# A change to a kernel

A Trainium2 kernel in Tile. Each change is traced through the code before it is run; then its result is given, and at the end why.

## The inputs

From the reference program:

~~~python
D_MODEL = 1024
BATCH = 1
SEQ = 256
DEPTH = 2
GRID_W = 64
CTX_LEN = 256
HEAD_DIM = 64
DIFF_HEADS = 4
DIFF_V_DIM = 2 * HEAD_DIM
WIN_Q_HEADS = 8
WIN_KV_HEADS = 2
WINDOW = 128
WIN_BLOCK = 128
Q_BLOCK = 128
ROPE_BASE = 10000.0
DIFF_QK_W = DIFF_HEADS * 2 * HEAD_DIM
DIFF_VW = DIFF_HEADS * DIFF_V_DIM
WIN_Q_W = WIN_Q_HEADS * HEAD_DIM
WIN_KV_W = WIN_KV_HEADS * HEAD_DIM
Q_W = DIFF_QK_W + WIN_Q_W
KV_W = DIFF_QK_W + DIFF_VW + 2 * WIN_KV_W
ATTN_PROJ_W = Q_W + KV_W
MIX_W = DIFF_VW + WIN_Q_W
HYENA_ORDER = 2
SHORT_CONV = 3
FILTER_EMB = 33
FILTER_HID = 64
FILTER_OUT_SCALE = 0.05
DECAY_TARGET = 1e-2
FAST_DECAY_PCT = 0.3
SLOW_DECAY_PCT = 1.5
N_EXPERTS = 16
N_GROUPS = 4
EXPERTS_PER_GROUP = N_EXPERTS // N_GROUPS
TOP_K = 2
EXPERT_FF = 1024
MOE_BLOCK = 128
LN_EPS = 1e-5
DEEPNORM_ALPHA = (2 * DEPTH) ** 0.25
DEEPNORM_BETA = (8 * DEPTH) ** -0.25
NEG_INF = -1e30
kernel_name = 'hybrid_diffattn_wingqa_hyena_groupmoe'
~~~

The reference program's inputs, by name, type and shape:

~~~text
x: float32 [1, 256, 1024]
c: float32 [1, 1024]
ctx: float32 [1, 256, 1024]
c_ctx: float32 [1024]
mod_w: float32 [2, 1024, 6144]
mod_b: float32 [2, 6144]
ln_g: float32 [2, 2, 1024]
ln_b: float32 [2, 2, 1024]
attn_w_in: float32 [1, 1024, 2304]
attn_lambda: float32 [1, 4, 64]
attn_subln_g: float32 [1, 128]
attn_sink: float32 [1, 8]
attn_w_out: float32 [1, 1024, 1024]
hy_w_in: float32 [1, 1024, 3072]
hy_conv_w: float32 [1, 3, 3072]
hy_conv_b: float32 [1, 3072]
hy_ffn_w_in: float32 [1, 33, 64]
hy_ffn_w_hid: float32 [1, 2, 64, 64]
hy_ffn_b: float32 [1, 3, 64]
hy_sin_freq: float32 [1, 3, 64]
hy_ffn_w_out: float32 [1, 64, 4096]
hy_skip: float32 [1, 2, 1024]
hy_w_out: float32 [1, 1024, 1024]
router_w: float32 [1024, 16]
router_bias: float32 [16]
exp_w_gate: float32 [2, 16, 1024, 1024]
exp_w_up: float32 [2, 16, 1024, 1024]
exp_w_down: float32 [2, 16, 1024, 1024]
~~~

## The kernel

This version passes the check below. Parts that the changes do not touch are left out, as marked.

~~~python
import math
from contextlib import ExitStack
import concourse.bass as bass
import concourse.tile as tile
from concourse import mybir
F32 = mybir.dt.float32
F32R = mybir.dt.float32r
BF16 = mybir.dt.bfloat16
I32 = mybir.dt.int32
AF = mybir.ActivationFunctionType
ALU = mybir.AluOpType
AX = mybir.AxisListType
ET = mybir.EngineType
PSUM = bass.MemoryType.PSUM
DRAM = bass.MemoryType.DRAM
N, D, NE, FF = 256, 1024, 16, 1024
KC = D // 128
ALPHA = 4 ** 0.25
EPS = 1e-5
LAM_INIT = 0.8 - 0.6 * math.exp(0.0)
NEG = -1e30
# ... lines 22 to 30 stand in the diff
MOD_DVE = {(1, 0), (2, 0), (2, 1), (3, 0)}
# ... lines 32 to 43 stand in the diff
IOTAS = [32, 64, 128]
MAGIC = 12582912.0
C_HI = 6.28125
C_LO = 2 * math.pi - 6.28125
PI_F = 3.1415925
OI = 0
# ... lines 50 to 57 left out
def emit(tc, I, O):
# ... lines 59 to 61 left out
    with es:
        cp = es.enter_context(tc.tile_pool(name="cp", bufs=1))
# ... lines 64 to 66 left out
        dram = es.enter_context(tc.tile_pool(name="dram", bufs=1, space=DRAM))
# ... lines 68 to 75 left out
        def mbank(i=None):
# ... lines 77 to 79 left out
            return miscp.tile([128, 512], F32, name=f"mis{i}", tag=f"mis{i}")
        slots = {"turn": RING - 1, "more": 0}
        def wtile(i=None):
            if i is None:
                slots["turn"] = (slots["turn"] + 1) % (RING + slots["more"])
                i = slots["turn"] - RING
            if i < 0:
                return ring.tile([128, 2048], F32, name="w", tag="w")
            return slots["pool"].tile([128, 2048], F32, name=f"w{i}", tag=f"w{i}")
# ... lines 89 to 101 stand in the diff
            n = 1
            for s in shape:
                n *= s
            v = t[:, :n]
            if len(shape) == 2:
                v = v.rearrange("p (a b) -> p a b", a=shape[0])
            if cond is None:
                sp.dma_start(out=v, in_=src)
            else:
                sp.dma_start(out=v, in_=src, cond=cond)
            return v
        def r_(ap):
            return ap.bitcast(F32R)
        def split(v, hi, lo, eng=None):
            act.activation(r_(hi), v, AF.Copy)
            (eng or dve).tensor_tensor(out=r_(lo), in0=v, in1=hi, op=ALU.subtract)
        flip = [0]
        def evac(out, in_, eng=None):
            if eng is None:
                flip[0] ^= 1
                eng = "a" if flip[0] else "v"
            if eng == "a":
                act.activation(out, in_, AF.Copy)
            else:
                dve.tensor_copy(out, in_)
        blob = cp.tile([128, BKEEP], F32, name="blob")
        ident = blob[:, OI:OI + 128]
# ... lines 129 to 137 left out
        xs = cp.tile([128, 2, D], F32, name="xs")
# ... lines 139 to 153 left out
        def setup(ip):
# ... lines 155 to 198 left out
            lp = ip.tile([128, 2, 64], F32, name="lp")
# ... lines 200 to 206 left out
        mdram = dram.tile([2, 4, 8, 128], F32, name="mdram")
# ... lines 208 to 235 left out
        sums = {}
        def mod_fin(l, s, bank):
# ... lines 238 to 246 left out
            if s == 2:
                g2 = mcol(l, 5)
# ... lines 249 to 260 left out
        def mod_first():
            for h in range(2):
                bank = abank()
                for i in range(4):
# ... lines 265 to 268 left out
                    for k in range(2):
                        for v in range(2):
                            j = 2 * k + v
                            pe.matmul(bank[32 * j:32 * j + 32, :], cz[:, 2 * i + k, :], w[:, k, v], start=(i == 0), stop=(i == 3),
                                      tile_position=(0, 32 * j))
# ... lines 274 to 304 left out
        def ln_core(r, xn, e=0, halves=1):
            mv, rs = ln_stats(r, e)
            w_ = D // halves
            for h in range(halves):
                s_ = slice(w_ * h, w_ * h + w_)
                dve.tensor_scalar(out=xn[:, s_], in0=r[:, s_], scalar1=mv[:, 0:1], scalar2=rs, op0=ALU.subtract, op1=ALU.mult)
        def transpose_affine(dstT, xn, sc, sh, t, bank=mbank):
# ... lines 312 to 329 left out
        def out_weights(src):
            return [load(src[256 * i:256 * i + 256, :].rearrange("(k p) n -> p k n", p=128), [2, 1024]) for i in range(4)]
        def stage_h2():
            return hp.tile([128, 2, D], F32, name="h2", tag="h2")
        def mixer_tail(l, stage, mixT, wout, R):
            g1b, G2, B2 = (mod_bc(stage, l, v, nm, sp) for v, nm in enumerate(("g1b", "G2", "B2")))
# ... lines 336 to 342 stand in the diff
            dve.memset(rws, 0.0)
            dve.tensor_tensor(out=rws[:, :, 0:16], in0=rw, in1=ca[:, :, None].to_broadcast([128, KC, NE]), op=ALU.mult)
            lcol = stage.tile([128, 1], F32, name="lcol", tag="lcol")
            dve.memset(lcol, 0.0)
            for kc in range(KC):
                pe.matmul(lg[0:16, 256:257], rw[:, kc, :], cb[:, kc:kc + 1], start=(kc == 0), stop=(kc == KC - 1))
            dve.tensor_copy(lcol[0:16, :], lg[0:16, 256:257])
            def project(t, banks, kh):
                for kc, hf in kh:
# ... lines 352 to 354 left out
            def normalize(t, banks):
                r = rr_[t]
                for hf in range(2):
                    s_ = slice(512 * hf, 512 * hf + 512)
# ... lines 359 to 361 left out
                ln_core(r, xs[:, t, :], halves=2)
            def logits(t, engs):
                for c0 in range(0, KC, 4):
                    tb = mbank()
                    for dc in range(c0, c0 + 4):
                        pe.transpose(tb[:, 128 * (dc - c0):128 * (dc - c0) + 128], xs[:, t, 128 * dc:128 * dc + 128], ident)
                    evac(xnT[:, c0:c0 + 4, 128 * t:128 * t + 128], tb.rearrange("p (a b) -> p a b", a=4), engs[c0 // 4])
                for c0 in range(0, KC, 4):
# ... lines 370 to 376 stand in the diff
                pool.tensor_tensor(out=h2[:, t, :], in0=xs[:, t, :], in1=G2, op=ALU.mult)
                return pool.tensor_tensor(out=h2[:, t, :], in0=h2[:, t, :], in1=B2, op=ALU.add).ins
            rr_ = [stage.tile([128, D], F32, name=f"lnr{t}", tag=f"lnr{t}") for t in range(2)]
            lng, lnb = (row_bc(stage, I[nm][l, 0:1, :], nm, sp) for nm in ("ln_g", "ln_b"))
            prj = [[abank(), abank()] for _ in range(2)]
            project(0, prj[0], [(kc, hf) for kc in range(KC) for hf in range(2)])
            normalize(0, prj[0])
            h2_ops(0)
            m = project(1, prj[1], [(kc, hf) for hf in range(2) for kc in range(KC)])
# ... lines 386 to 393 left out
            with tc.issue_after(last):
                for t in range(2):
                    pool.tensor_tensor(out=xs[:, t, :], in0=xs[:, t, :], in1=lng, op=ALU.mult)
                    pool.tensor_tensor(out=xs[:, t, :], in0=xs[:, t, :], in1=lnb, op=ALU.add)
            def T(name, shape):
                return stage.tile(shape, F32, name=name, tag=name, bufs=1)
            mx = T("r_mx", [128, 2])
            dve.tensor_reduce(out=mx, in_=lg[:, 0:32].rearrange("p (t e) -> p t e", t=2), axis=AX.X, op=ALU.max, negate=True)
            e_ = rp.tile([128, 2, 16], F32, name="r_e", tag="r_e", bufs=1)
# ... lines 403 to 408 stand in the diff
            for t in range(2):
                dve.scalar_tensor_tensor(out=se[:, t, :], in0=e_[:, t, :], scalar=rsum[:, t:t + 1], in1=rb, op0=ALU.mult, op1=ALU.add)
            s4 = se.rearrange("p t (g a b) -> p t g a b", g=4, a=2)
            hi, ps = T("r_hi", [128, 2, 4, 2]), T("r_ps", [128, 2, 4, 2])
            hh, pm = T("r_hh", [128, 2, 4]), T("r_pm", [128, 2, 4])
            dve.tensor_tensor(out=hi, in0=s4[:, :, :, :, 0], in1=s4[:, :, :, :, 1], op=ALU.max)
            dve.tensor_tensor(out=ps, in0=s4[:, :, :, :, 0], in1=s4[:, :, :, :, 1], op=ALU.add)
            dve.tensor_tensor(out=hh, in0=hi[:, :, :, 0], in1=hi[:, :, :, 1], op=ALU.add)
# ... lines 417 to 447 left out
            ws = rp.tile([128, 2], F32, name="r_ws", tag="r_ws", bufs=1)
# ... lines 449 to 455 left out
                dve.tensor_tensor(out=R["wt"], in0=sc, in1=ws[:, :, None].to_broadcast([128, 2, 16]), op=ALU.mult)
            def permute(mp):
# ... lines 458 to 463 left out
                dve.tensor_scalar(out=R["ints"][:, 0], in0=ki, scalar1=4, scalar2=511, op0=ALU.arith_shift_right, op1=ALU.bitwise_and)
                dve.tensor_scalar(out=R["ints"][:, 1], in0=ki, scalar1=15, scalar2=15, op0=ALU.bitwise_and, op1=ALU.bitwise_xor)
# ... lines 466 to 468 left out
                num = mp.tile([128, 16], F32, name="s_num", tag="s_num", bufs=1)
                dve.tensor_copy(num, R["ints"][:, 1])
                dve.tensor_tensor(out=Q, in0=num[:, :, None].to_broadcast([128, 16, 16]), in1=i16[:, None, :].to_broadcast([128, 16, 16]),
                                  op=ALU.is_equal)
                for nm in ("rank", "wt"):
                    dve.tensor_tensor(out=big, in0=R[nm][:, :, None, :].to_broadcast([128, 2, 16, 16]),
                                      in1=Q[:, None].to_broadcast([128, 2, 16, 16]), op=ALU.mult)
# ... lines 476 to 485 stand in the diff
                ts.append(load(src(nm, i), [2, 1024], cond, len(ts) if new else None))
                if len(ts) == most:
                    break
            return ts
        def hots(mp, tb_, base, S, between=None):
# ... lines 491 to 497 stand in the diff
                dve.tensor_scalar(out=rb_, in0=rank[:, :, 0], scalar1=-float(base), scalar2=None, op0=ALU.add)
                rk = [rb_[:, t:t + 1] for t in range(2)]
            for t in range(2):
                dve.tensor_scalar(out=Pu[:, t, :], in0=io[:, 0:S], scalar1=rk[t], scalar2=None, op0=ALU.is_equal)
            if between:
                between()
            for t in range(2):
                dve.tensor_scalar(out=Pw[:, t, :], in0=io, scalar1=rk[t], scalar2=wt[:, t],
                                  op0=ALU.is_equal, op1=ALU.mult)
            return Pu, Pw
# ... lines 508 to 519 stand in the diff
                G = 128 // S
                nn = D // G
                gb = turn_mis(E)
                for t in range(2):
                    for j in range(G):
                        pe.matmul(gb[S * j:S * j + S, 0:nn], Pu[:, t, :], E["h2"][:, t, nn * j:nn * j + nn],
                                  start=(t == 0), stop=(t == 1), tile_position=(0, S * j))
                evac(xg[:, 0:nn], gb[:, 0:nn], "v")
                tb = turn_mis(E)
                nb = nn // 128
                for b in range(nb):
                    pe.transpose(tb[:, 128 * b:128 * b + 128], xg[:, 128 * b:128 * b + 128], ident)
                evac(xeT.rearrange("p (j b) s -> p b j s", b=nb), tb[:, 0:nn].rearrange("p (b j s) -> p b j s", b=nb, s=S), "v")
            else:
                for c0 in range(0, KC, 4):
                    gb = turn_mis(E)
                    for dc in range(c0, c0 + 4):
# ... lines 537 to 543 stand in the diff
            evac(PT, tb[:, 0:N], "v")
# ... lines 545 to 612 stand in the diff
                fl = dict(start=(kc == 0), stop=(kc == KC - 1))
                for (base, S) in sw:
                    xeT = xe_of(E, base, S)
                    G = 128 // S
                    nn = 1024 // G
                    for m in range(2):
                        w = E["w"][2 * i + m][:, k, :]
                        if S == 128:
                            for hf in range(2):
                                pe.matmul(A[base][2 * m + hf], xeT[:, kc, :], w[:, 512 * hf:512 * hf + 512], **fl)
                        else:
                            for j in range(G):
                                pe.matmul(A[base][m][S * j:S * j + S, 0:nn], xeT[:, kc, :], w[:, nn * j:nn * j + nn],
                                          tile_position=(0, S * j), **fl)
# ... lines 627 to 651 stand in the diff
                touch_silu()
            sw, bank = CL[cls], E["bank"] + E["mis"]
            A = {base: bank[4 * bi:4 * bi + (4 if S == 128 else 2)] for bi, (base, S) in enumerate(sw)}
            i0, i1 = 4 * part // parts, 4 * (part + 1) // parts
# ... lines 656 to 733 stand in the diff
                    return (R["rank"][:, :, 0:1], R["wt"][:, :, 0:1]) if p == 0 else (R["rankP"][:, :, rnk(p):rnk(p) + 1], R["wtP"][:, :, rnk(p):rnk(p) + 1])
                def branch(n, cls, run, sure=False):
                    if cls == [32] and not sure:
                        with tc.If(n > 0):
                            run(32)
                    elif len(cls) == 1:
                        run(cls[0])
                    else:
                        k = 2 if len(cls) > 3 else 1
                        with tc.If(n <= cls[k - 1]) as a:
                            branch(n, cls[:k], run, sure)
# ... lines 745 to 764 stand in the diff
                    xg[p] = mp.tile([128, 256], F32, name="xge", tag="xge", bufs=1), mp.tile([128, 2, 128], F32, name="Pwe", tag="Pwe", bufs=1)
                    gb = turn_mis(E)
                    for t in range(2):
                        dve.tensor_scalar(out=Pu[:, t, :], in0=iot[32][:, 0:32], scalar1=rank[:, t], scalar2=None, op0=ALU.is_equal)
                        for j in range(4):
                            pe.matmul(gb[32 * j:32 * j + 32, 0:256], Pu[:, t, :], h2[:, t, 256 * j:256 * j + 256],
                                      start=(t == 0), stop=(t == 1), tile_position=(0, 32 * j))
                    for t in range(2):
                        dve.tensor_scalar(out=xg[p][1][:, t, :], in0=iot[32], scalar1=rank[:, t], scalar2=wt[:, t], op0=ALU.is_equal, op1=ALU.mult)
                    evac(xg[p][0], gb[:, 0:256], "v")
                def gather_b(p, E, eng="v"):
                    nxt[p] = mp.tile([128, 1024], F32, name="xe0", tag="xe0", bufs=1)
                    tb = turn_mis(E)
                    for b in range(2):
                        pe.transpose(tb[:, 128 * b:128 * b + 128], xg[p][0][:, 128 * b:128 * b + 128], ident)
                    evac(nxt[p][:, 0:256].rearrange("p (j b s) -> p b j s", b=2, s=32), tb[:, 0:256].rearrange("p (b j s) -> p b j s", b=2, s=32), eng)
                def gather_c(p, E):
# ... lines 782 to 797 stand in the diff
                    if p == 0:
# ... lines 799 to 822 stand in the diff
                            gather_b(p + 1, E)
# ... lines 824 to 842 stand in the diff
                        gather_b(p + 1, E)
# ... lines 844 to 850 stand in the diff
                if l == 0:
                    for t in range(2):
                        ln_core(xs[:, t, :], xs[:, t, :], 1)
        hp = es.enter_context(tc.tile_pool(name="hp", bufs=1))
        def hm(shape, nm):
            return hp.tile(shape, F32, name=nm, tag="h2")
        rp = es.enter_context(tc.tile_pool(name="rp", bufs=1))
        def routing_tables():
            r = {nm: rp.tile([128, 2, 16], F32, name=nm, tag=nm, bufs=2) for nm in ("rank", "wt", "rankP", "wtP")}
            r["sort"] = rp.tile([128, 3, 16], F32, name="sort", tag="sort")
            r["ints"] = rp.tile([128, 3, 16], I32, name="ints", tag="ints", bufs=2)
            return r
        R = routing_tables()
        mixT = hm([128, KC, N], "mixT")
        with tc.tile_pool(name="s0", bufs=1) as s0:
            hT = s0.tile([128, KC, 512], F32, name="hT0")
# ... lines 867 to 907 left out
            def proj(c0, width, toks, fin):
                st = {}
                def piece(t):
# ... lines 911 to 915 left out
                    bank = abank()
# ... lines 917 to 968 left out
                sums = sm.tile([128, 2], F32, name="sums")
# ... lines 970 to 993 left out
                sums = sm.tile([128, 2], F32, name="sums")
# ... lines 995 to 1081 left out
            for hh in range(2):
                tb = mbank()
                for h in range(2 * hh, 2 * hh + 2):
                    for qc in range(2):
                        c0 = 256 * (h - 2 * hh) + 128 * qc
# ... lines 1087 to 1090 left out
        if True:
            wo = out_weights(I["attn_w_out"][0])
            rmore = more_ring(0)
            with tc.tile_pool(name="s0b", bufs=1, reuse_waits="tile") as s0b:
                h2, first = mixer_tail(0, s0b, mixT, wo, R)
# ... lines 1096 to 1098 left out
        def filt_mlp():
# ... lines 1100 to 1113 left out
            hid = zT
            kdim = 33
            for a in range(3):
# ... lines 1117 to 1129 left out
                hid, kdim = h, 64
# ... lines 1131 to 1135 left out
        def spec_loads(o, q):
            c0 = FQ * q
# ... lines 1138 to 1147 left out
        def filt_spec(o, q):
            hs, FF = fl_state["hs"], fl_state["FF"]
            c0 = FQ * q
# ... lines 1151 to 1167 left out
        def filler(p):
            if p == 0:
                filt_mlp()
                spec_loads(*oq[0])
            for i in [i for i, p_ in enumerate(FILL) if p_ == p]:
                filt_spec(*oq[i])
                if i + 1 < len(oq):
                    spec_loads(*oq[i + 1])
        def win_tile(s, i, slot=None):
            return load(wi[512 * i:512 * i + 512, 512 * s:512 * s + 512].rearrange("(k p) n -> p k n", p=128), [4, 512], slot=slot)
        with tc.tile_pool(name="fp", bufs=1, reuse_waits="tile", side="right") as fp:
            wi = I["hy_w_in"][0]
# ... lines 1180 to 1186 stand in the diff
        if True:
            hTh = hm([128, KC, N], "hTh")
            with tc.tile_pool(name="s1a", bufs=1) as sa:
                x1T = sa.tile([128, 2, D], F32, name="x1T")
                vT = sa.tile([128, 2, D], F32, name="vT")
                scr = {nm: sa.tile([128, 2, 512], F32, name=nm) for nm in ("ed", "su", "ms", "md")}
                hT = sa.tile([128, KC, N], F32, name="hT1", tag="hT1")
                hTl = sa.tile([128, KC, N], F32, name="hTl", tag="x2c")
                wsp = {}
                def win_loads(s):
                    ws = [win_tile(s, i) if s or i >= NAHEAD else ws0[i] for i in range(2)]
# ... lines 1198 to 1211 left out
                gb = sa.tile([128, 2, D], F32, name="gb", tag="Y", bufs=2)
# ... lines 1213 to 1222 left out
                def win(s):
                    for cc in range(4):
                        ch = 4 * s + cc
                        b = abank()
                        for kc in range(KC):
                            w = [w_[:, kc % 4, 128 * cc:128 * cc + 128] for w_ in wsp[s][kc // 4]]
                            low = (hTl if s < 4 else x2_[1])[:, kc, :]
# ... lines 1230 to 1247 left out
                def fwd(src, sp_, s):
                    s_ = slice(512 * s, 512 * s + 512)
# ... lines 1250 to 1266 left out
                    Y = sa.tile([128, 2, 2, 512], F32, name="Y", tag="Y", bufs=2)
# ... lines 1268 to 1270 left out
                def inv1(Y, s):
                    s_ = slice(512 * s, 512 * s + 512)
# ... lines 1273 to 1314 left out
            with tc.tile_pool(name="s1b", bufs=1, reuse_waits="tile") as s1b:
# ... lines 1316 to 1357 left out
    iw = np.concatenate([g(a).T / 256 for a in eo for g in (np.cos, lambda a: -np.sin(a))], 1)
# ... lines 1359 to 1376 left out
    arrays, I = {}, {}
# ... lines 1378 to 1381 left out
        I[name] = nc.dram_tensor(f"in_{name}", a.shape, mybir.dt.from_np(a.dtype), kind="ExternalInput").ap()
# ... lines 1383 to 1387 left out
~~~

## The check

Each version is built for the chip and then run in the instruction-level simulator with its race detector on. The run must end, and the outputs must be finite and agree with the reference within bounds. A version can fail by a data race, a semaphore race, a deadlock, NaN or inf, wrong values, a read of memory that it has not written, or a refusal by the build. The simulator fills memory that was never written with NaN and refuses most reads of bytes that still belong to an earlier tile. Tile gives a tile its slot at its first write; tiles of one tag take their slots in the order in which the code first writes them, while other ready work may be reordered; a deadlock over slots is found when the kernel is built.

## Change 1, to the kernel above

~~~diff
--- before.py
+++ after.py
@@ -22,9 +22,12 @@
 BIG = 1e30
 PAD = -3e38
 RING = 12
-MORE = [4, 6]
-ORDER = [4, 1, 6, 3, 5, 10, 0, 8, 2, 9, 7, 11, 12, 13]
-FILL = [3, 4, 5, 6, 7, 9, 10, 12]
+MORE = [3, 5]
+DENSE = 2
+ORDER = [2, 3, 4, 5, 6, 7, 8, 9, 10, 11, 12, 13]
+NPOS = 2 + len(ORDER)
+PIECES = {1 + i: (i // 4, i // 2 % 2, i % 2) for i in range(4 * DENSE)}
+FILL = [7, 8, 9, 10, 10, 11, 11, 12]
 MODS = (12, 34)
 MLAG = 2
 RLAG = 3
@@ -32,12 +35,9 @@
 PARTS = {0: 4, 1: 2}
 PARTSD = {0: 2, 1: 2}
 FIRST = 4
-MANY = 3
-WIDE = [128, 256]
-RARE = [p for p in range(2, 16) if ORDER[p - 2] > 9]
-AHEAD = [15, 15]
+RARE = [p for p in range(2, NPOS) if ORDER[p - 2] > 9]
+AHEAD = [NPOS - 1, NPOS - 1]
 NAHEAD = 1
-TURN = 11
 WPOOL = [[]] * 6
 WSPLIT = [1, 2, 3, 4, 5]
 FQ = 256
@@ -89,13 +89,16 @@
         def more_ring(l):
             pool_ = tc.tile_pool(name=f"ring{l}", bufs=1, reuse_waits="tile")
             slots["pool"] = pool_.__enter__()
-            return pool_
+            xp = tc.tile_pool(name=f"xp{l}", bufs=1, reuse_waits="tile")
+            slots["xp"] = xp.__enter__()
+            return xp, pool_
         def all_slots(n):
             slots["more"] = n
             slots["turn"] = RING + n - 1
         def less_ring(pool_):
             all_slots(0)
-            pool_.__exit__(None, None, None)
+            for p_ in pool_:
+                p_.__exit__(None, None, None)
         def load(src, shape, cond=None, slot=None):
             t = wtile(slot)
             v = t
@@ -336,7 +339,7 @@
             early = expert_loads(l, 0, most=MORE[l], new=True)
             all_slots(MORE[l])
             ca, cb = fold[:, l, 0], fold[:, l, 1]
-            xnT = stage.tile([128, KC, N], F32, name="xnT", tag="hT")
+            xnT = slots["xp"].tile([128, KC, N], F32, name="xnT", tag="xnT")
             h2 = stage_h2()
             lg = abank()
             rws = stage.tile([128, KC, 32], F32, name="rws", tag="rws")
@@ -370,7 +373,7 @@
                     for j in range(4):
                         pe.matmul(lg[32 * j:32 * j + 32, 128 * t:128 * t + 128], rws[:, c0 + j, :], xnT[:, c0 + j, 128 * t:128 * t + 128],
                                   start=(c0 == 0), stop=(c0 > 0), tile_position=(0, 32 * j))
-                lp = xnT[:, 0, 128 * t:128 * t + 128]
+                lp = stage.tile([128, 128], F32, name="lp", tag="lp", bufs=2)
                 dve.tensor_scalar(out=lp, in0=lg[:, 128 * t:128 * t + 128], scalar1=lcol, scalar2=None, op0=ALU.add)
                 pe.matmul(lg[:, 272 + 16 * t:288 + 16 * t], lp, gsum, start=True, stop=True)
             def h2_ops(t):
@@ -403,6 +406,9 @@
             ssum = T("r_s", [128, 2])
             for t in range(2):
                 act.activation(e_[:, t, :], lg[:, 16 * t:16 * t + 16], AF.Exp, bias=mx[:, t:t + 1], accum_out=ssum[:, t:t + 1])
+            for kc in range(KC):
+                act.activation(xnT[:, kc, :], xnT[:, kc, :], AF.Identity, bias=cb[:, kc:kc + 1], scale=ca[:, kc:kc + 1])
+            R["h2T"] = xnT
             rsum = rp.tile([128, 2], F32, name="r_rs", tag="r_rs", bufs=1)
             dve.reciprocal(rsum, ssum)
             se = T("r_se", [128, 2, 16])
@@ -476,10 +482,11 @@
                     dve.tensor_reduce(out=R[nm + "P"], in_=big, axis=AX.X, op=ALU.add)
             R["permute"], R["weights"] = permute, weights
             return h2, first
+        def expert_of(l, nm, idx):
+            return I[nm][l, idx] if isinstance(idx, int) else I[nm][l, bass.ds(idx, 1)].rearrange("o k f -> (o k) f")
         def expert_loads(l, idx, cond=None, have=(), most=12, new=False):
             def src(nm, i):
-                a = I[nm][l, idx] if isinstance(idx, int) else I[nm][l, bass.ds(idx, 1)].rearrange("o k f -> (o k) f")
-                return a[256 * i:256 * i + 256, :].rearrange("(k p) f -> p k f", p=128)
+                return expert_of(l, nm, idx)[256 * i:256 * i + 256, :].rearrange("(k p) f -> p k f", p=128)
             order = [(nm, i) for i in range(4) for nm in ("exp_w_gate", "exp_w_up")] + [("exp_w_down", i) for i in range(4)]
             ts = list(have)
             for nm, i in order[len(ts):]:
@@ -491,7 +498,7 @@
             rank, wt = tb_
             io = iot[S]
             Pu = mp.tile([128, 2, S], F32, name="Pu", tag="Pu", bufs=1)
-            Pw = mp.tile([128, 2, 128], F32, name="Pw", tag="Pw")
+            Pw = mp.tile([128, 2, 128], F32, name="Pw", tag="Pw", bufs=1)
             rk = [rank[:, t] for t in range(2)]
             if base:
                 rb_ = sm.tile([128, 2], F32, name="rb_")
@@ -508,12 +515,7 @@
         def turn_mis(E):
             E["turn"] ^= 1
             return E["mis"][E["turn"]]
-        def put(out, low, in_):
-            if low is None:
-                evac(out, in_, "v")
-            else:
-                split(in_, out, low)
-        def gather(hot, S, E, PT, xeT, low=None):
+        def gather(hot, S, E, PT, xeT):
             Pu, Pw = hot
             if S < 128:
                 xg = spare(E)
@@ -537,7 +539,7 @@
                         for t in range(2):
                             pe.matmul(gb[:, (dc - c0) * S:(dc - c0 + 1) * S], E["h2"][:, t, 128 * dc:128 * dc + 128], Pu[:, t, :],
                                       start=(t == 0), stop=(t == 1))
-                    put(xeT[:, c0:c0 + 4, :], None if low is None else low[:, c0:c0 + 4, :], gb.rearrange("p (a b) -> p a b", a=4))
+                    evac(xeT[:, c0:c0 + 4, :], gb.rearrange("p (a b) -> p a b", a=4), "v")
             tb = turn_mis(E)
             for t in range(2):
                 pe.transpose(tb[:, 128 * t:128 * t + 128], Pw[:, t, :], ident)
@@ -545,68 +547,17 @@
         def touch_silu():
             act.activation(dumm, epsc[:, 0:1], AF.Silu)
         def xe_of(E, base, S):
-            c0 = 0 if base == 0 else 1024 + 512 * (base // 64 - 2)
-            return E["xe"][c0 // 1024][:, c0 % 1024:c0 % 1024 + KC * S].rearrange("p (k s) -> p k s", s=S)
+            if E["all"]:
+                return E["h2T"][:, :, base:base + S]
+            return E["xe"][:, 0:KC * S].rearrange("p (k s) -> p k s", s=S)
         def spare(E):
             return E["aTs"][:, 0:4].rearrange("p a b -> p (a b)")
         def expert_gather(mp, E, cls):
-            if cls == 256:
-                for t in range(2):
-                    xeT, low = E["x"][128 * t] if "x" in E else (xe_of(E, 128 * t, 128), None)
-                    for c0 in range(0, KC, 4):
-                        tb = turn_mis(E)
-                        for dc in range(c0, c0 + 4):
-                            pe.transpose(tb[:, 128 * (dc - c0):128 * (dc - c0) + 128], E["h2"][:, t, 128 * dc:128 * dc + 128], ident)
-                        put(xeT[:, c0:c0 + 4, :], None if low is None else low[:, c0:c0 + 4, :], tb.rearrange("p (a b) -> p a b", a=4))
-                return
-            for bi, (base, S) in enumerate(CL[cls]):
+            E["all"] = cls == 256
+            if not E["all"]:
+                S = cls
                 if not (E["early"] and S == 32):
-                    xeT, low = E["x"][base] if "x" in E else (xe_of(E, base, S), None)
-                    gather(hots(mp, E["tab"], base, S), S, E, E["PTs"][:, bi, :], xeT, low)
-        def flat(t):
-            return t.rearrange("p a b -> p (a b)")
-        def products(E, w, outs, start, stop):
-            wd = E["to"][0][0].shape[1]
-            for c in range(0, 512, wd):
-                hi, lo = E["to"][E["part"] % len(E["to"])]
-                E["part"] += 1
-                split(w[:, c:c + wd], hi, lo)
-                for out, a in outs:
-                    for i, (x, y) in enumerate(((a[0], hi), (a[1], hi), (a[0], lo))):
-                        pe.matmul(out[:, c:c + wd], r_(x), r_(y), start=start and i == c == 0, stop=stop and i == 2 and c + wd == 512)
-        def arena_of(mp):
-            T = lambda tag: mp.tile([128, 2048 if tag == "aTs" else 1024], F32, name=tag, tag=tag, bufs=1)
-            return T("aTs"), [T("xe0"), T("xe1")]
-        def operands(arena, cls):
-            h, x = arena
-            if cls == 128:
-                return [(h[:, 0:1024], h[:, 1024:2048])], x
-            return [(h[:, 0:1024], x[0]), (h[:, 1024:2048], x[1])], []
-        def pieces(T, E, cls, more):
-            b = [T("buf0"), T("buf1")]
-            wd = 512 if cls == 128 else 256
-            E["part"] = 0
-            E["to"] = [(t[:, c:c + wd], t[:, c + wd:c + 2 * wd]) for t in more + b for c in range(0, 1024, 2 * wd)]
-        def many_first(mp, E, cls):
-            blocks, bank = CL[cls], E["bank"] + E["mis"]
-            A = {base: bank[4 * bi:4 * bi + (4 if S == 128 else 2)] for bi, (base, S) in enumerate(blocks)}
-            def T(tag, shape=[128, 1024]):
-                return mp.tile(shape, F32, name=tag, tag=tag, bufs=1)
-            if cls not in WIDE:
-                E["aTs"], E["xe"] = T("aTs", [128, 16, 128]), [T("xe0"), T("xe1")]
-                expert_gather(mp, E, cls)
-                expert_up(E, blocks, A, 0, 4)
-                return
-            ops, more = operands(arena_of(mp), cls)
-            E["x"] = {base: [a.rearrange("p (k s) -> p k s", s=S) for a in o] for (base, S), o in zip(blocks, ops)}
-            expert_gather(mp, E, cls)
-            pieces(T, E, cls, more)
-            for kc in range(KC):
-                for m in range(2):
-                    for hf in range(2):
-                        products(E, E["w"][2 * (kc // 2) + m][:, kc % 2, 512 * hf:512 * hf + 512],
-                                 [(A[base][2 * m + hf], [x[:, kc, :] for x in E["x"][base]]) for base, _ in blocks], kc == 0, kc == KC - 1)
-            del E["x"]
+                    gather(hots(mp, E["tab"], 0, S), S, E, E["PT"], xe_of(E, 0, S))
         def expert_up(E, sw, A, i0, i1):
             for kc in range(2 * i0, 2 * i1):
                 i, k = kc // 2, kc % 2
@@ -627,25 +578,25 @@
         def halves_of(E, base, S):
             n = 8 * S
             wd = min(n, 512)
-            to = E["hid"][base // 128] if "hid" in E else [E["aTs"][:, base // 16:] if "aTs" in E else None, None]
-            return [[E["buf"][base // 128][:, q * wd:q * wd + wd]] + [t if t is None else t[:, q * wd // 128:(q * wd + wd) // 128, :] for t in to] + [wd]
-                    for q in range(n // wd)]
+            aT = E["aTs"][:, base // 16:]
+            return [(E["buf"][base // 128][:, q * wd:q * wd + wd], aT[:, q * wd // 128:(q * wd + wd) // 128, :], wd) for q in range(n // wd)]
         def expert_act(E, sw, A):
             for (base, S) in sw:
                 prs = [(A[base][0], A[base][1])] if S < 128 else [(A[base][0], A[base][2]), (A[base][1], A[base][3])]
-                for (ac, _, _, wd), (g, u) in zip(halves_of(E, base, S), prs):
+                for (ac, _, wd), (g, u) in zip(halves_of(E, base, S), prs):
                     act.activation(ac, g[:, 0:wd], AF.Silu)
                     dve.tensor_tensor(out=ac, in0=ac, in1=u[:, 0:wd], op=ALU.mult)
         def expert_turn(E, sw):
             i = 0
             for (base, S) in sw:
-                for ac, aT, low, wd in halves_of(E, base, S):
+                for ac, aT, wd in halves_of(E, base, S):
                     tb = E["bank"][i]
                     i += 1
                     for b in range(wd // 128):
                         pe.transpose(tb[:, 128 * b:128 * b + 128], ac[:, 128 * b:128 * b + 128], ident)
-                    put(aT, low, tb[:, 0:wd].rearrange("p (a b) -> p a b", b=128))
+                    evac(aT, tb[:, 0:wd].rearrange("p (a b) -> p a b", b=128), "v")
         def expert_first(mp, E, cls, part, parts):
+            E["all"] = cls == 256
             if part == 0:
                 expert_gather(mp, E, cls)
             if part == parts - 1:
@@ -656,78 +607,101 @@
             expert_up(E, sw, A, i0, i1)
             if i1 == 4:
                 expert_act(E, sw, A)
-        def many_down(mp, E, cls, g2b):
-            def T(tag, shape=[128, 1024]):
-                return mp.tile(shape, F32, name=tag, tag=tag, bufs=1)
+        def expert_down(E, cls, g2, k0, k1):
             blocks, bank = CL[cls], E["bank"] + E["mis"]
-            touch_silu()
-            A = {base: bank[4 * bi:4 * bi + (4 if S == 128 else 2)] for bi, (base, S) in enumerate(blocks)}
-            E["buf"] = [T("buf0"), T("buf1")]
-            expert_act(E, blocks, A)
-            if cls in WIDE:
-                ops, more = operands(arena_of(mp), cls)
-                E["hid"] = [[a.rearrange("p (a b) -> p a b", b=128) for a in o] for o in ops]
+            if k0 == 0:
                 expert_turn(E, blocks)
-                pieces(T, E, cls, more)
-            else:
-                E["aTs"] = T("aTs", [128, 16, 128])
-            expert_down(E, cls, g2b, 0, KC)
-        def expert_down(E, cls, g2b, k0, k1):
-            blocks, bank = CL[cls], E["bank"] + E["mis"]
-            wide = "hid" in E
-            if k0 == 0 and not wide:
-                expert_turn(E, blocks)
-            ys = {128: [4], 192: [0, 2], 256: [2, 6]}.get(cls, [2])
-            Y = {b[0]: bank[y0:y0 + 2] for y0, b in zip(ys, blocks)}
-            for c in range(2 * k0, 2 * k1):
-                kc, hf = c // 4 * 2 + c % 2, c // 2 % 2
-                w = E["w"][8 + kc // 2][:, kc % 2, 512 * hf:512 * hf + 512]
-                if wide:
-                    products(E, w, [(Y[base][hf], [a[:, kc, :] for a in E["hid"][bi]]) for bi, (base, _) in enumerate(blocks)], kc == 0, kc == KC - 1)
-                    continue
+            Y = {b[0]: bank[y0:y0 + 2] for y0, b in zip({128: [4], 256: [2, 6]}.get(cls, [2]), blocks)}
+            for kc in range(k0, k1):
+                w = E["w"][8 + kc // 2][:, kc % 2, :]
+                fl = dict(start=kc == 0, stop=kc == KC - 1)
                 for (base, S) in blocks:
                     aT = E["aTs"][:, base // 16:base // 16 + S // 16, :]
                     G = 128 // S
-                    q = (kc + hf * (G // 2)) % G
                     j, b = kc // (8 // G), kc % (8 // G)
-                    fl = dict(start=kc < G, stop=kc >= KC - G)
-                    if S < 128:
-                        fl["tile_position"] = (0, S * q)
-                    out = Y[base][hf][S * q:S * q + S, :]
-                    pe.matmul(out, aT[:, b, S * j:S * j + S], w, **fl)
-            if wide and k1 == KC:
-                E["buf"] = [E["mp"].tile([128, 1024], F32, name=f"buf{i}", tag=f"buf{i}", bufs=1) for i in range(2)]
-            E.pop("hid", None)
+                    lhs = aT[:, b, S * j:S * j + S]
+                    if S == 128:
+                        for hf in range(2):
+                            pe.matmul(Y[base][hf], lhs, w[:, 512 * hf:512 * hf + 512], **fl)
+                    else:
+                        nn = D // G
+                        for q in range(G):
+                            pe.matmul(Y[base][0][S * q:S * q + S, 0:nn], lhs, w[:, nn * q:nn * q + nn], tile_position=(0, S * q), **fl)
             if k1 < KC:
                 return
-            def scaled(hf):
-                s_ = slice(512 * hf, 512 * hf + 512)
-                for bi, (base, S) in enumerate(blocks):
-                    dve.tensor_tensor(out=E["buf"][bi][:, s_], in0=Y[base][hf], in1=g2b[:, s_], op=ALU.mult)
+            g2b, g2r = g2
             if cls == 256:
                 for hf in range(2):
-                    scaled(hf)
+                    s_ = slice(512 * hf, 512 * hf + 512)
+                    for bi, (base, S) in enumerate(blocks):
+                        dve.tensor_tensor(out=E["buf"][bi][:, s_], in0=Y[base][hf], in1=g2b[:, s_], op=ALU.mult)
                 for t in range(2):
                     dve.scalar_tensor_tensor(out=xs[:, t, :], in0=E["buf"][t], scalar=E["tab"][1][:, t], in1=xs[:, t, :],
                                              op0=ALU.mult, op1=ALU.add)
                 return
-            o0 = {128: [0, 1, 2, 3], 192: [4, 5, 0, 1]}.get(cls, [4, 5, 2, 3])
-            for hf in range(2):
-                s_ = slice(512 * hf, 512 * hf + 512)
-                scaled(hf)
-                for t in range(2):
-                    ob = bank[o0[2 * hf + t]]
-                    for bi in range(len(blocks)):
-                        pe.matmul(ob, E["PTs"][:, bi, 128 * t:128 * t + 128], E["buf"][bi][:, s_], start=(bi == 0), stop=(bi == len(blocks) - 1))
+            S, buf, y = cls, E["buf"][0], Y[0]
+            ob = [bank[i] for i in ([0, 1, 2, 3] if S == 128 else [4, 5, 3, 1])]
+            if S == 128:
+                for hf in range(2):
+                    s_ = slice(512 * hf, 512 * hf + 512)
+                    dve.tensor_tensor(out=buf[:, s_], in0=y[hf], in1=g2b[:, s_], op=ALU.mult)
+                    for t in range(2):
+                        pe.matmul(ob[2 * t + hf], E["PT"][:, 128 * t:128 * t + 128], buf[:, s_], start=True, stop=True)
+            else:
+                G = 128 // S
+                nn = D // G
+                if S == 32:
+                    dve.tensor_tensor(out=buf[:, 0:nn], in0=y[0][:, 0:nn], in1=g2r, op=ALU.mult)
+                else:
+                    for q in range(G):
+                        r = slice(S * q, S * q + S)
+                        dve.tensor_tensor(out=buf[r, 0:nn], in0=y[0][r, 0:nn], in1=g2b[r, nn * q:nn * q + nn], op=ALU.mult)
+                for t, q in ([(0, 0), (0, 2), (1, 1), (1, 3), (0, 1), (0, 3), (1, 0), (1, 2)] if S == 32 else [(0, 0), (0, 1), (1, 0), (1, 1)]):
+                    r = slice(S * q, S * q + S)
+                    c0 = nn * q
+                    pe.matmul(ob[2 * t + c0 // 512][:, c0 % 512:c0 % 512 + nn], E["PT"][r, 128 * t:128 * t + 128], buf[r, 0:nn],
+                              start=True, stop=True, tile_position=(S * q, 0))
+            for t in range(2):
+                for hf in range(2):
+                    s_ = slice(512 * hf, 512 * hf + 512)
+                    dve.tensor_tensor(out=xs[:, t, s_], in0=xs[:, t, s_], in1=ob[2 * t + hf], op=ALU.add)
+        def dense_loads(l, ix, half, down):
+            if down:
+                w = expert_of(l, "exp_w_down", ix)
+                return [load(w[512 * half + 256 * i:512 * half + 256 * i + 256, :].rearrange("(k p) f -> p k f", p=128), [2, 1024]) for i in range(2)]
+            ws = [expert_of(l, nm, ix) for nm in ("exp_w_gate", "exp_w_up")]
+            return [[load(w[512 * i:512 * i + 512, 512 * half:512 * half + 512].rearrange("(k p) f -> p k f", p=128), [4, 512]) for i in range(2)]
+                    for w in ws]
+        def dense_up(mp, E, ws, h2T):
+            hid = mp.tile([128, 4, N], F32, name="hid", tag="hid", bufs=1)
+            for fb in range(4):
+                b = E["bank"][4 + fb % 2]
+                for m in range(2):
+                    for kc in range(KC):
+                        pe.matmul(b[:, N * m:N * m + N], ws[m][kc // 4][:, kc % 4, 128 * fb:128 * fb + 128], h2T[:, kc, :],
+                                  start=(kc == 0), stop=(kc == KC - 1))
+                act.activation(hid[:, fb, :], b[:, 0:N], AF.Silu)
+                dve.tensor_tensor(out=hid[:, fb, :], in0=hid[:, fb, :], in1=b[:, N:2 * N], op=ALU.mult)
+            return hid
+        def dense_down(mp, E, ws, hid, wt, g2b):
             for hf in range(2):
                 s_ = slice(512 * hf, 512 * hf + 512)
                 for t in range(2):
-                    dve.tensor_tensor(out=xs[:, t, s_], in0=xs[:, t, s_], in1=bank[o0[2 * hf + t]], op=ALU.add)
-        CL = {32: [(0, 32)], 64: [(0, 64)], 128: [(0, 128)], 192: [(0, 128), (128, 64)], 256: [(0, 128), (128, 128)]}
+                    b = E["bank"][4 + t]
+                    for fb in range(4):
+                        pe.matmul(b, hid[:, fb, 128 * t:128 * t + 128], ws[fb // 2][:, fb % 2, s_], start=(fb == 0), stop=(fb == 3))
+                    o = E["aTs"][:, 4 * t:4 * t + 4].rearrange("p a b -> p (a b)")
+                    dve.scalar_tensor_tensor(out=o, in0=b, scalar=wt[:, t], in1=g2b[:, s_], op0=ALU.mult, op1=ALU.mult)
+                    dve.tensor_tensor(out=xs[:, t, s_], in0=xs[:, t, s_], in1=o, op=ALU.add)
+        CL = {32: [(0, 32)], 64: [(0, 64)], 128: [(0, 128)], 256: [(0, 128), (128, 128)]}
         ENG = [ET.PE, ET.Activation, ET.DVE, ET.Pool, ET.SP]
         def moe(l, h2, R, first, filler, ahead):
             with tc.tile_pool(name=f"mp{l}", bufs=2, reuse_waits="tile") as mp:
                 g2b = mod_bc(mp, l, 3, "g2b", pool)
+                g2r = mp.tile([128, 256], F32, name="g2r", tag="g2r", bufs=1)
+                for q in range(4):
+                    pool.dma_start(out=g2r[32 * q:32 * q + 32, :], in_=mdram[l, 3].rearrange("a b -> (a b)")[None, 256 * q:256 * q + 256].to_broadcast([32, 256]))
+                g2 = g2b, g2r
                 def rnk(p):
                     return p if p < 2 else ORDER[p - 2] + 2
                 def tables(p):
@@ -745,20 +719,15 @@
                         with a.Else():
                             branch(n, cls[k:], run, sure)
                 def expert(p):
-                    E = {"h2": h2, "tab": tables(p), "early": p == 0 or p in nxt}
-                    E["PTs"] = mp.tile([128, 2, N], F32, name="PTs", tag="PTs", bufs=1)
-                    E["mp"] = mp
+                    E = {"h2": h2, "h2T": R["h2T"], "tab": tables(p), "early": p == 0 or p in nxt, "all": False}
+                    E["PT"] = mp.tile([128, N], F32, name="PT", tag="PT", bufs=1)
                     E["bank"], E["mis"], E["turn"] = [abank(i) for i in range(6)], [mbank(i) for i in range(2)], 0
-                    if many(p):
-                        return E
                     E["aTs"] = mp.tile([128, 16, 128], F32, name="aTs", tag="aTs", bufs=1)
-                    E["xe"] = [nxt.pop(p) if p in nxt else mp.tile([128, 1024], F32, name="xe0", tag="xe0", bufs=1)]
+                    E["xe"] = nxt.pop(p) if p in nxt else mp.tile([128, 1024], F32, name="xe0", tag="xe0", bufs=1)
                     return E
                 nxt, xg = {}, {}
-                def many(p):
-                    return 1 < p < NE and ORDER[p - 2] < MANY
                 def ahead_of(p):
-                    return p == 1 or 1 < p < NE and FIRST <= ORDER[p - 2] <= 9
+                    return p == 1 or 1 < p < NPOS and FIRST <= ORDER[p - 2] <= 9
                 def gather_a(p, E):
                     rank, wt = tables(p)
                     Pu = mp.tile([128, 2, 32], F32, name="Pue", tag="Pue", bufs=1)
@@ -782,16 +751,16 @@
                     tb = turn_mis(E)
                     for t in range(2):
                         pe.transpose(tb[:, 128 * t:128 * t + 128], xg[p][1][:, t, :], ident)
-                    evac(E["PTs"][:, 0, :], tb[:, 0:N], "v")
+                    evac(E["PT"], tb[:, 0:N], "v")
                 def rest(E):
-                    E["xe"].append(mp.tile([128, 1024], F32, name="xe1", tag="xe1", bufs=1))
                     E["buf"] = [mp.tile([128, 1024], F32, name=f"buf{i}", tag=f"buf{i}", bufs=1) for i in range(2)]
                 E = expert(0)
                 hot = hots(mp, E["tab"], 0, 32, R["weights"])
-                gather(hot, 32, E, E["PTs"][:, 0, :], xe_of(E, 0, 32))
+                gather(hot, 32, E, E["PT"], xe_of(E, 0, 32))
                 R["permute"](mp)
                 second = expert_loads(l, 1, most=MORE[l])
-                for p in range(NE):
+                hid = {}
+                for p in range(NPOS):
                     if p == AHEAD[l]:
                         ahead()
                     n = nc.values_load(R["ints"][0:1, 0, rnk(p):rnk(p) + 1], engines=ENG, min_val=0, max_val=256)
@@ -799,24 +768,25 @@
                         ts = first
                     else:
                         ix = nc.values_load(R["ints"][0:1, 1, rnk(p):rnk(p) + 1], engines=[ET.SP], min_val=0, max_val=NE - 1)
-                        lead = 1 < p < NE and ORDER[p - 2] == 0
-                        ts = expert_loads(l, ix, cond=None if lead else (n > 0), have=second if p == 1 else ())
+                        ts = expert_loads(l, ix, cond=n > 0, have=second if p == 1 else (), most=8)
+                        if p in PIECES:
+                            r, half, down = PIECES[p]
+                            iw = nc.values_load(R["ints"][0:1, 1, 2 + r:3 + r], engines=[ET.SP], min_val=0, max_val=NE - 1)
+                            dw = dense_loads(l, iw, half, down)
+                        ts = expert_loads(l, ix, cond=n > 0, have=ts)
                         E = expert(p)
                     E["w"] = ts
-                    if not many(p):
-                        rest(E)
+                    rest(E)
                     if p and E["early"]:
                         gather_c(p, E)
                     if p and ahead_of(p + 1):
                         gather_a(p + 1, E)
                     most = 256 if p < 2 else min(256, 2 * N // (ORDER[p - 2] + 1))
                     cls = [c for c in CL if c < most] + [min(c for c in CL if c >= most)]
-                    if many(p):
-                        cls = [c for c in cls if c not in (192, 256)] + [256] * (cls[-1] > 128)
                     if p in RARE:
                         def whole(c_):
                             expert_first(mp, E, c_, 0, 1)
-                            expert_down(E, c_, g2b, 0, KC)
+                            expert_down(E, c_, g2, 0, KC)
                         with tc.If(n > 0):
                             branch(n, cls, whole, sure=True)
                         if ahead_of(p + 1):
@@ -824,19 +794,14 @@
                         if filler:
                             filler(p)
                         continue
-                    if many(p):
-                        if lead:
-                            cls = [c_ for c_ in cls if c_ in WIDE]
-                        branch(n, cls, lambda c_: many_first(mp, E, c_), sure=lead)
-                        branch(n, cls, lambda c_: many_down(mp, E, c_, g2b), sure=lead)
-                        if ahead_of(p + 1):
-                            gather_b(p + 1, E, "a")
-                        if filler:
-                            filler(p)
-                        continue
                     parts = PARTS.get(p, 1)
                     for part in range(parts):
                         branch(n, cls, lambda c_: expert_first(mp, E, c_, part, parts))
+                    if p in PIECES:
+                        if down:
+                            dense_down(mp, E, dw, hid[r], R["wtP"][:, :, 2 + r:3 + r], g2b)
+                        else:
+                            hid[r] = dense_up(mp, E, dw, R["h2T"])
                     if ahead_of(p + 1):
                         if p == 0:
                             gather_a(1, E)
@@ -844,7 +809,7 @@
                     d_ = PARTSD.get(p, 1)
                     ds = [(KC * i // d_, KC * (i + 1) // d_) for i in range(d_)]
                     for k0, k1 in ds:
-                        branch(n, cls, lambda c_: expert_down(E, c_, g2b, k0, k1))
+                        branch(n, cls, lambda c_: expert_down(E, c_, g2, k0, k1))
                     if filler:
                         filler(p)
                 act.activation(dumm, epsc[:, 0:1], AF.Sqrt)
@@ -1180,7 +1145,6 @@
             ws0 = []
             def ahead():
                 ws0.extend(win_tile(0, i, -1) for i in range(NAHEAD))
-                slots["turn"] = TURN
             moe(0, h2, R, first, filler, ahead)
         less_ring(rmore)
         R = routing_tables()
~~~

### Trace

1. The hunks, in order.
 - Constants: `MORE` becomes `[3, 5]`. `DENSE`, `NPOS` (14) and `PIECES` are new, and `ORDER` is 2..13. `FILL`, `RARE` and `AHEAD` move; `MANY`, `WIDE` and `TURN` go.
 - `more_ring`/`less_ring`: a second pool `xp{l}`, with a tuple returned.
 - `mixer_tail`: `xnT` moves from the stage tag "hT" to `xp`. `lp` gets its own tag with two buffers. Eight in-place `Identity` activations make `R["h2T"]`.
 - `expert_of` is factored out. `Pw` goes to one buffer. The `put`, `products`, `many_*` and `pieces` helpers are removed.
 - `xe_of`/`expert_gather`: class 256 reads `h2T`; `xe` is one tile.
 - `expert_down`: new output layout, with row-tiled scatter matmuls for S < 128.
 - `dense_loads`, `dense_up`, `dense_down`: tag "hid", banks 4 and 5, scratch in `aTs`.
 - `moe`: `g2r`, tag "PT", new load order with the dense tiles inside it. `slots["turn"] = TURN` goes.

2. Space. One ring slot is 2048*4 = 8 KiB. `xnT` is 8*256*4 = 8 KiB, so ring plus `xp` are even in both layers. In `mp`: `xe1` -4 KiB, `PTs` to `PT` -1 KiB, `Pw` -1 KiB, `hid` +4 KiB, `g2r` +1 KiB; the sum is -1 KiB. The stage gains 1 KiB for `lp` and drops `xnT`. Pool exits run `xp` and then ring, which is last-in first-out. Closed.

3. `h2T` values. The logits use `rws = rw * ca` on `xnT` plus `rw` against `cb`, so `ca` and `cb` are the columns of G2 and B2. `Identity` with `scale=ca`, `bias=cb` gives xn*G2+B2 transposed, the same as `h2_ops`. The Trainium skill (ScalarE page) allows [128,1] pointer scale and bias, and lists identity among the cheap functions. Does `lp` still overwrite `xnT[:, 0]`? No: it is a separate tile now, so block 0 survives. The logits matmuls read `xnT` before the in-place write, and Tile orders that.

4. Coverage of experts. `rnk(p)` = `ORDER[p-2]+2` runs over columns 4..15 for p = 2..13, and p = 0, 1 take columns 0 and 1. Columns 2 and 3 go through `PIECES`: p=1 is (0,0,0), p=2 (0,0,1), p=3 (0,1,0), p=4 (0,1,1), and p=5..8 the same with r=1. Every up piece is followed by its down at the next position, so `hid[r]` exists. Tokens that did not choose the expert need weight zero; the class-256 line `scalar=E["tab"][1][:, t]` of the base kernel already adds all tokens unmasked, so the tables hold zeros there.

5. Dense shapes. Gate tile i holds rows 512i + 128k + p, and `ws[m][kc // 4][:, kc % 4, ...]` matches. Down tile i holds rows 512*half + 256i + 128k, and `ws[fb // 2][:, fb % 2, s_]` matches. In bank b, group m=0 (columns 0..255) finishes before m=1 starts; m=1's `start` clears bits but not data, and no further add goes to columns 0..255. Banks 4 and 5 were free: `expert_act` has read `A` by the end of `expert_first`. `aTs` as scratch in `dense_down` is written before `expert_turn` refills it, on the same tile. Closed.

6. Ring slots, l=0: 12 + 3 = 15. An up position writes 8 + 4 + 4 = 16 tiles. Does the 16th deadlock? It needs the slot of the position's first gate tile, whose readers are in `expert_first`. That block reads `E["w"][0..7]` only, so it does not need the 16th. The load is written earlier in the code than that reader, but a slot is given at the first write and other ready work may go ahead. `dense_up` needs tiles 9..12 and `expert_down` tiles 13..16, both after. There is no cycle. For l=1 there are 17 slots for 16 tiles.

7. RARE positions put all 12 tiles in one `If`, so those 12 must fit at once. At l=0 the three early tiles use named slots; if the unprinted line loads the rest of expert 0 through the turn, that is 9, and then `second` makes 12. p=1 adds 9+4 = 13 (25); p=2..8 add 14,16,14,16,14,16,14 (129); p=9..12 add 48 (177). 177 mod 15 = 12, so p=13 starts with w0..w2 and takes 9 ring slots. `ahead` holds one ring slot at p=13: 10 of 12. The removed `TURN = 11` gives the same next index, 12. Whether `spec_loads` draws on the ring is left out; the agreement with 11 suggests it does not.

8. `expert_down` for S=32. `nn`=256, and quadrant q of bank 2 sums `w[:, 256q:256q+256]` over kc = 0..7, with start at 0 and stop at 7. j = kc//2, b = kc%2 agrees with hidden index 256j + 128b + p from `expert_turn`. All 128 rows of `y[0][:, 0:256]` are written before the DVE reads them. `g2r` row 32q+i holds columns 256q.., matching. For S=64, each half uses `g2b[r, 512q..]`. The scatter needs `PT` rows repeated every S. `Pw` compares the full 128-wide `iot[S]`, and the old layout spread partial sums over the q groups and contracted all 128 rows with `PT`, so the repeat is there.

9. Row tiles. `tile_position=(S*q, 0)` gives PE writes from different row tiles. The Trainium skill (PSUM page) warns that different row tiles writing one bank at once collide, and Tile gives only queue order there. For S=64 the four outputs are banks 4, 5, 3, 1, all distinct. For S=32 the order is:
 - (0,0) row 0 bank 4; (0,2) row 64 bank 5; (1,1) row 32 bank 3; (1,3) row 96 bank 1.
 - (0,1) row 32 bank 4; (0,3) row 96 bank 5; (1,0) row 0 bank 3; (1,2) row 64 bank 1.
 Can (0,1) overlap (0,0) in bank 4? (0,1) shares row group 32 with (1,1), so it streams after (1,1). The Trainium skill (TensorE page) has matmuls monotone in start and end, so (0,0) ends no later than (1,1). Likewise (0,3) follows (1,3) on row 96, behind (0,2). (1,0) and (1,2) start after (0,1) and (0,3), hence after the first use of banks 3 and 1. The list order separates every pair. A stricter detector that demands a semaphore would object; nothing printed shows one. The later `start` in a bank clears bits only, and nothing accumulates afterwards.

10. Other names. `E["all"]` is set in `expert` and again per class at the head of `expert_first`, before `xe_of`. Class 256 skips `gather` and does not read `PT`. `nxt` "xe0" for p+1 waits for `expert_first(p)`, the last reader. Classes: p=2 has limit 170, so 32, 64, 128, 256; p=3 has 128. `FILL` ends at 12 < 14 with eight entries. `Pw` with one buffer is consumed inside its own `gather`. All hold.

11. Weighing. No certain fault was found. The riskiest new access is the S=32 scatter into shared banks from two row tiles, closed by the `[(0, 0), (0, 2), (1, 1), (1, 3), ...]` order. Next is the 16-tiles-in-15-slots order, closed by `expert_first` using only the first eight tiles. The forecast is a pass, with a bank conflict or a slot deadlock as the remaining risk.

Verdict before the run: it passes the check (chance of passing: 68 in 100).

### Result

The version failed with a data race.

~~~text
PsumBankConflict: PSUM bank conflict (core 0): PE WRITE(acc4_1837) and the earlier PE WRITE(acc4_1837) both use PSUM bank 4, partitions 0-31, and nothing orders them: the earlier instruction is PE instruction #769 and engine PE is only synchronized with PE instructions through #768. PSUM collision: two Tensor Engine matmuls from different row tiles (stationary operands at SBUF partitions 0 and 32, tiling mode 32x128) write the same PSUM bank quadrant (partitions 0-127 and 0-127) without ordering. The PE array runs different row tiles of one tiling mode concurrently; on trn2 this is NRT error 1004 (PSUM_COLLISION) at 4 or more fp32 columns per matmul and silently wrong sums at 1-2 columns.
Prior Instruction I-2310 :  PE Matmult wait:S[Activation_49]>=185 out=[dt.float32@acc4_1837_set:[[512, 128], [1, 256]]] in=[dt.float32@buf0_1904_set:[[1024, 32], [1, 256]], dt.float32@PT_1832_set:[[256, 32], [1, 128]]] start_tensor_calc=True stop_tensor_calc=True tile_size=(32, 128) tile_position=(0, 0) 
Current Instruction I-2314 :  PE Matmult out=[dt.float32@acc4_1837_set+256:[[512, 128], [1, 256]]] in=[dt.float32@buf0_1904_set+32768:[[1024, 32], [1, 256]], dt.float32@PT_1832_set+8192:[[256, 32], [1, 128]]] start_tensor_calc=True stop_tensor_calc=True tile_size=(32, 128) tile_position=(32, 0)  update:S[PE_49]++1
~~~

## Trying a fix

Both instructions write `acc4_1837`, bank 4, in `expert_down` at S=32. I-2310, which is PE #769, is (t, q) = (0, 0): operands at partition 0, columns 0-255. I-2314, four matmuls later, is (0, 1): operands at partition 32, columns from 256. `ob[2 * t + c0 // 512]` puts q=0 and q=1 of one token half in one bank, and q=2 and q=3 in another, so all four output banks are shared by two row tiles. The new pair list changes only issue order; step 9 took that as separation, but row tiles run concurrently and PE is synchronized only through #768. A repair can give each row tile its own bank. Four banks hold 4 * 2 * 256 columns exactly, so no wait is needed. At S=64 each bank already has one writer.

~~~diff
--- before.py
+++ after.py
@@ -657,9 +657,14 @@
                         r = slice(S * q, S * q + S)
                         dve.tensor_tensor(out=buf[r, 0:nn], in0=y[0][r, 0:nn], in1=g2b[r, nn * q:nn * q + nn], op=ALU.mult)
-                for t, q in ([(0, 0), (0, 2), (1, 1), (1, 3), (0, 1), (0, 3), (1, 0), (1, 2)] if S == 32 else [(0, 0), (0, 1), (1, 0), (1, 1)]):
+                for t, q in [(t, q) for t in range(2) for q in range(G)]:
                     r = slice(S * q, S * q + S)
-                    c0 = nn * q
-                    pe.matmul(ob[2 * t + c0 // 512][:, c0 % 512:c0 % 512 + nn], E["PT"][r, 128 * t:128 * t + 128], buf[r, 0:nn],
+                    o, c0 = (ob[q], nn * t) if S == 32 else (ob[2 * t + q], 0)
+                    pe.matmul(o[:, c0:c0 + nn], E["PT"][r, 128 * t:128 * t + 128], buf[r, 0:nn],
                               start=True, stop=True, tile_position=(S * q, 0))
+            if S == 32:
+                for q in range(4):
+                    s_ = slice(256 * q, 256 * q + 256)
+                    dve.tensor_tensor(out=xs[:, :, s_], in0=xs[:, :, s_], in1=ob[q][:, 0:512].rearrange("p (t c) -> p t c", t=2), op=ALU.add)
+                return
             for t in range(2):
                 for hf in range(2):
~~~

Banks 4, 5, 3 and 1 now belong to q = 0, 1, 2 and 3 alone; the halves t=0 and t=1 fill columns 0-255 and 256-511. The second `start` clears bits, not the first half's data, and nothing accumulates there. Each add reads one bank and names the matching 256 columns of both token halves of `xs`. No tile or bank is added. The remaining risk is a fault in later dense pieces or ring loads that the race hid. Chance of passing: 79 in 100.

The patched version passed the check.

The run passed, so with one row tile per output bank at S=32 the detector finds no unordered pair, and the outputs agree; the patched version was not run on a chip. The patch cures the fault and adds no wait between the matmuls. It keeps the row-tiled scatter and gives up only the interleaved pair list; each S=32 add now needs both token halves of its bank. No other printed place needs mending.

## Why change 1 failed

The deciding rule is the Trainium skill's PSUM page, repeated in the message: different row tiles may not write one bank at the same time, and software must order them. Disjoint columns do not help.

Before the change the scatter contracted all 128 rows in one matmul, with no `tile_position`, and the printed tiled matmuls used row 0 only, as in `(0, S * j)`.

A chip is exposed too: 256 columns exceed the 4 at which the skill page and the message give error 1004. Whether the three matmuls between always separate the pair on silicon was not run.

The trace in hindsight. Step 9 found the pair and the rule, then closed it with "The list order separates every pair." Two things went unproved. That (0,1) waits for (1,1) because they share row group 32 was inferred from no cited rule. Second, monotone start and end gives only that (0,0) ends no later than (1,1) ends; back-to-back matmuls overlap fill and drain, so (0,1) may start before that. The skill page the step cited asks for synchronization by software, and Tile gives queue order only, so neither list order nor distance is a dependency. The same argument closed the pairs in banks 5, 3 and 1, and it fails there too. `c0 // 512` with `nn` = 256, beside `tile_position=(S * q, 0)`, showed the shared bank before the run. The step even noted that a stricter detector would object; step 11 then called the access closed by the list order and kept a bank conflict only as a remaining risk.

The patched version passed with the values of step 8 and the ring order of step 6 as the change left them, so neither hid a second fault that this check finds.

To carry over. When a change adds matmuls with a nonzero row in `tile_position`, list the output bank and quadrant of each row tile; two row tiles of one tiling mode in one bank and quadrant need a real wait or an explicit drain between them, or separate banks or quadrants, since queue order, disjoint columns and interleaved issue do not order them.
